# AdaLN modulation work: the prologue's matrix-vector products and their reduction, and the placement of later modulation rows beside the index key and attention phases

A Trainium2 kernel in raw Bass, reviewed for correctness before it was run.

## The reference

~~~python
import math
import jax, jax.numpy as jnp
from jax import lax
import numpy as np
D_MODEL = 2048
BATCH = 1
SEQ = 256
DEPTH = 2
CHUNK = 64
N_MIXERS = 2
N_A = (DEPTH + 1) // 2
N_B = DEPTH // 2
RMS_EPS = 1e-6
A_HEAD = 64
A_HEADS = D_MODEL // A_HEAD
A_DECAY_LORA = max(32, int(round(1.8 * D_MODEL ** 0.5 / 32)) * 32)
A_AAA_LORA = max(32, int(round(1.8 * D_MODEL ** 0.5 / 32)) * 32)
A_MV_LORA = max(32, int(round(1.3 * D_MODEL ** 0.5 / 32)) * 32)
A_GATE_LORA = max(32, int(round(0.6 * D_MODEL ** 0.8 / 32)) * 32)
A_GN_EPS = A_HEAD * 1e-5
B_HEADS = 16
B_HEAD_DIM = 128
B_KV_RANK = 512
B_IDX_HEADS = 8
B_IDX_DIM = 128
TOPK_MAX = 256
Q_BLOCK = 128
B_Q_W = B_HEADS * B_HEAD_DIM
B_QI_W = B_IDX_HEADS * B_IDX_DIM
B_IN_W = B_Q_W + B_KV_RANK + B_QI_W + B_IDX_DIM + B_IDX_HEADS
B_SCALE = B_HEAD_DIM ** -0.5
B_IDX_W_SCALE = (B_IDX_HEADS ** -0.5) * (B_IDX_DIM ** -0.5)
D_FF = ((8 * D_MODEL // 3 + 255) // 256) * 256
kernel_name = 'hybrid_rwkv7_dsa_adaln_encoder'
def _rmsnorm(x):
    xf = x.astype(jnp.float32)
    return (xf * lax.rsqrt(jnp.mean(xf * xf, axis=-1, keepdims=True) + RMS_EPS)).astype(x.dtype)
def _modulate(x, shift, scale):
    return _rmsnorm(x) * (1 + scale[:, None, :]) + shift[:, None, :]
def _rwkv7_scan(r, w, k, v, kk, a):
    B, T, H, N = r.shape
    def step(S, inp):
        r_t, w_t, k_t, v_t, kk_t, a_t = inp
        sa = jnp.einsum('bhij,bhj->bhi', S, -kk_t)
        S = (S * w_t[:, :, None, :]
             + sa[..., None] * (kk_t * a_t)[:, :, None, :]
             + v_t[..., None] * k_t[:, :, None, :])
        y = jnp.einsum('bhij,bhj->bhi', S, r_t)
        return S, y
    xs = tuple(jnp.moveaxis(t, 1, 0) for t in (r, w, k, v, kk, a))
    S0 = jnp.zeros((B, H, N, N), jnp.float32)
    _, ys = lax.scan(step, S0, xs)
    return jnp.moveaxis(ys, 0, 1)
def _rwkv7_mixer(h, v_first, mu, w_rkv, w0, w1, w2, a0, a1, a2, g1, g2,
                 k_k, k_a, r_k, ln_w, ln_b, w_o, vres):
    B, T, D = h.shape
    f32 = jnp.float32
    h_prev = jnp.pad(h, ((0, 0), (1, 0), (0, 0)))[:, :T]
    dx = h_prev - h
    xr, xw, xk, xv, xa, xg = (h + dx * mu[i] for i in range(6))
    r = xr @ w_rkv[0]
    k = xk @ w_rkv[1]
    v = xv @ w_rkv[2]
    w_log = -jax.nn.softplus(-(w0 + jnp.tanh(xw @ w1) @ w2).astype(f32)) - 0.5
    decay = jnp.exp(-jnp.exp(w_log))
    if vres is None:
        v_first = v
    else:
        v0, v1, v2 = vres
        v = v + (v_first - v) * jax.nn.sigmoid(v0 + (xv @ v1) @ v2)
    a = jax.nn.sigmoid((a0 + (xa @ a1) @ a2).astype(f32))
    g = jax.nn.sigmoid(xg @ g1) @ g2
    def heads(t):
        return t.astype(f32).reshape(B, T, A_HEADS, A_HEAD)
    kk = heads(k * k_k)
    kk = kk / jnp.maximum(jnp.linalg.norm(kk, axis=-1, keepdims=True), 1e-12)
    k = k.astype(f32) * (1 + (a - 1) * k_a)
    r_h, k_h, v_h, w_h, a_h = heads(r), heads(k), heads(v), heads(decay), heads(a)
    y = _rwkv7_scan(r_h, w_h, k_h, v_h, kk, a_h)
    mean = jnp.mean(y, axis=-1, keepdims=True)
    var = jnp.mean(jnp.square(y - mean), axis=-1, keepdims=True)
    y = ((y - mean) * lax.rsqrt(var + A_GN_EPS)).reshape(B, T, D) * ln_w + ln_b
    bonus = jnp.sum(r_h * k_h * r_k, axis=-1, keepdims=True) * v_h
    y = (y + bonus.reshape(B, T, D)) * g
    return y.astype(h.dtype) @ w_o, v_first
def _dsa_mixer(h, w_in, kv_norm, kidx_norm, w_uk, w_uv, w_o):
    B, T, D = h.shape
    f32 = jnp.float32
    proj = h @ w_in
    q, c_kv, q_idx, k_idx, w_idx = jnp.split(
        proj, [B_Q_W, B_Q_W + B_KV_RANK, B_Q_W + B_KV_RANK + B_QI_W,
               B_Q_W + B_KV_RANK + B_QI_W + B_IDX_DIM], axis=-1)
    q = q.reshape(B, T, B_HEADS, B_HEAD_DIM)
    c_kv = _rmsnorm(c_kv) * kv_norm
    q_idx = q_idx.reshape(B, T, B_IDX_HEADS, B_IDX_DIM)
    k_idx = _rmsnorm(k_idx) * kidx_norm
    w_idx = w_idx * B_IDX_W_SCALE
    topk = min(TOPK_MAX, T // 4)
    nb = T // Q_BLOCK
    key_pos = jnp.arange(T, dtype=jnp.int32)
    q_pos = key_pos.reshape(nb, Q_BLOCK)
    def to_blocks(t):
        return jnp.moveaxis(t.reshape((B, nb, Q_BLOCK) + t.shape[2:]), 1, 0)
    def block(args):
        q_b, qi_b, wi_b, pos_b = args
        limit = (pos_b // CHUNK + 1) * CHUNK
        rel = jnp.maximum(jnp.einsum('bqhd,bsd->bqhs', qi_b, k_idx), 0)
        score = jnp.einsum('bqh,bqhs->bqs', wi_b, rel).astype(f32)
        admissible = key_pos[None, :] < limit[:, None]
        score = jnp.where(admissible[None], score, -jnp.inf)
        _, sel = lax.top_k(score, topk)
        valid = sel < limit[None, :, None]
        ckv_sel = jax.vmap(lambda kv, ix: kv[ix])(c_kv, sel)
        q_lat = jnp.einsum('bqhd,hdc->bqhc', q_b, w_uk)
        logits = jnp.einsum('bqhc,bqkc->bqhk', q_lat, ckv_sel).astype(f32) * B_SCALE
        logits = jnp.where(valid[:, :, None, :], logits, -jnp.inf)
        p = jax.nn.softmax(logits, axis=-1).astype(h.dtype)
        o_lat = jnp.einsum('bqhk,bqkc->bqhc', p, ckv_sel)
        o = jnp.einsum('bqhc,hcd->bqhd', o_lat, w_uv)
        return o.reshape(B, Q_BLOCK, B_Q_W)
    o = lax.map(block, (to_blocks(q), to_blocks(q_idx), to_blocks(w_idx), q_pos))
    o = jnp.moveaxis(o, 0, 1).reshape(B, T, B_Q_W)
    return o @ w_o
def _swiglu(h, w1, w3, w2):
    return (jax.nn.silu(h @ w1) * (h @ w3)) @ w2
def setup_inputs(seed: int = 0) -> dict:
    key = jax.random.key(seed)
    ks = iter(jax.random.split(key, 40))
    def nrm(shape, scale):
        return scale * jax.random.normal(next(ks), shape, jnp.float32)
    def unif(shape, lo, hi):
        return jax.random.uniform(next(ks), shape, jnp.float32, lo, hi)
    D = D_MODEL
    n_res = N_A - 1
    return {
        'x': nrm((BATCH, SEQ, D), 1.0),
        'c': nrm((BATCH, D), 1.0),
        'ada_w': nrm((DEPTH, D, 6 * D), D ** -0.5),
        'ada_b': nrm((DEPTH, 6 * D), 0.02),
        'a_mu': unif((N_A, 6, D), 0.0, 1.0),
        'a_w_rkv': nrm((N_A, 3, D, D), D ** -0.5),
        'a_w0': unif((N_A, D), -6.0, -1.0),
        'a_w1': nrm((N_A, D, A_DECAY_LORA), D ** -0.5),
        'a_w2': nrm((N_A, A_DECAY_LORA, D), 0.1 * A_DECAY_LORA ** -0.5),
        'a_a0': nrm((N_A, D), 0.1),
        'a_a1': nrm((N_A, D, A_AAA_LORA), D ** -0.5),
        'a_a2': nrm((N_A, A_AAA_LORA, D), 0.5 * A_AAA_LORA ** -0.5),
        'a_v0': nrm((n_res, D), 0.1),
        'a_v1': nrm((n_res, D, A_MV_LORA), D ** -0.5),
        'a_v2': nrm((n_res, A_MV_LORA, D), 0.5 * A_MV_LORA ** -0.5),
        'a_g1': nrm((N_A, D, A_GATE_LORA), D ** -0.5),
        'a_g2': nrm((N_A, A_GATE_LORA, D), A_GATE_LORA ** -0.5),
        'a_k_k': 0.85 + nrm((N_A, D), 0.05),
        'a_k_a': 1.0 + nrm((N_A, D), 0.05),
        'a_r_k': nrm((N_A, A_HEADS, A_HEAD), 0.1),
        'a_ln_w': 1.0 + nrm((N_A, D), 0.05),
        'a_ln_b': nrm((N_A, D), 0.02),
        'a_w_o': nrm((N_A, D, D), D ** -0.5),
        'b_w_in': nrm((N_B, D, B_IN_W), D ** -0.5),
        'b_kv_norm': 1.0 + nrm((N_B, B_KV_RANK), 0.05),
        'b_kidx_norm': 1.0 + nrm((N_B, B_IDX_DIM), 0.05),
        'b_w_uk': nrm((N_B, B_HEADS, B_HEAD_DIM, B_KV_RANK), B_KV_RANK ** -0.5),
        'b_w_uv': nrm((N_B, B_HEADS, B_KV_RANK, B_HEAD_DIM), B_KV_RANK ** -0.5),
        'b_w_o': nrm((N_B, B_Q_W, D), B_Q_W ** -0.5),
        'f_w1': nrm((DEPTH, D, D_FF), D ** -0.5),
        'f_w3': nrm((DEPTH, D, D_FF), D ** -0.5),
        'f_w2': nrm((DEPTH, D_FF, D), D_FF ** -0.5),
        'final_norm': 1.0 + nrm((D,), 0.05),
    }
def reference(x, c, ada_w, ada_b, a_mu, a_w_rkv, a_w0, a_w1, a_w2, a_a0, a_a1, a_a2,
              a_v0, a_v1, a_v2, a_g1, a_g2, a_k_k, a_k_a, a_r_k, a_ln_w, a_ln_b, a_w_o,
              b_w_in, b_kv_norm, b_kidx_norm, b_w_uk, b_w_uv, b_w_o,
              f_w1, f_w3, f_w2, final_norm):
    mod_all = jnp.einsum('bd,lde->lbe', jax.nn.silu(c), ada_w) + ada_b[:, None, :]
    v_first = None
    for i in range(DEPTH):
        shift1, scale1, gate1, shift2, scale2, gate2 = jnp.split(mod_all[i], 6, axis=-1)
        h = _modulate(x, shift1, scale1)
        j = i // N_MIXERS
        if i % N_MIXERS == 0:
            vres = None if j == 0 else (a_v0[j - 1], a_v1[j - 1], a_v2[j - 1])
            y, v_first = _rwkv7_mixer(h, v_first, a_mu[j], a_w_rkv[j], a_w0[j], a_w1[j], a_w2[j],
                                      a_a0[j], a_a1[j], a_a2[j], a_g1[j], a_g2[j],
                                      a_k_k[j], a_k_a[j], a_r_k[j], a_ln_w[j], a_ln_b[j],
                                      a_w_o[j], vres)
        else:
            y = _dsa_mixer(h, b_w_in[j], b_kv_norm[j], b_kidx_norm[j], b_w_uk[j], b_w_uv[j], b_w_o[j])
        x = x + gate1[:, None, :] * y
        h = _modulate(x, shift2, scale2)
        x = x + gate2[:, None, :] * _swiglu(h, f_w1[i], f_w3[i], f_w2[i])
    return _rmsnorm(x) * final_norm
_drawn_inputs = setup_inputs
def setup_inputs(seed=0):
    import zlib
    import numpy as np
    out = dict(_drawn_inputs(seed))
    spreads = {}
    factors = {'a_w1': 6.82, 'a_w2': 7.269, 'a_ln_b': 5.277, 'b_kv_norm': 3.98, 'b_kidx_norm': 3.303}
    for name, (base, spread) in spreads.items():
        noise = np.random.default_rng([zlib.crc32(name.encode()), seed]).standard_normal(out[name].shape)
        drawn = base * np.exp(spread * noise) if base else spread * noise
        out[name] = __import__('jax').numpy.asarray(drawn.astype(out[name].dtype))
    for name, factor in factors.items():
        out[name] = (out[name] * factor).astype(out[name].dtype)
    return out
~~~

## The kernel before

This version passed the check below.

Parts that the change does not touch are left out, as marked.

~~~python
from contextlib import ExitStack
import concourse.bass as bass
from concourse import mybir
P = 128
T = 256
D = 2048
KT = D // P
FF = 5632
FT = FF // P
HD = 64
C = 64
NC = T // C
COLS = 256
UK = 4
UNIT = UK * COLS
RAW, SPL = 8, 4
EARLY = 8
ADA_W, ADA_FIRST = 512, 48
DEC = -0.6065306597126334
NEG = -3.0e38
TAKEN = -3.3e38
BAR = -1.0e30
TOPK = 64
HEADS, KVR, IH = 16, 512, 8
IDX_SCALE = (IH ** -0.5) * (128 ** -0.5)
ATT_SCALE = 128 ** -0.5
RMS_EPS = 1e-6
GN_EPS = HD * 1e-5
F32 = mybir.dt.float32
F32R = mybir.dt.float32r
ALU = mybir.AluOpType
ACT = mybir.ActivationFunctionType
AX = mybir.AxisListType.X
MUL, ADD, SUB, MAX = ALU.mult, ALU.add, ALU.subtract, ALU.max
PV_MU, PV_W0, PV_A0, PV_KK, PV_KA, PV_RK, PV_LNW, PV_LNB, PV_FN = 0, 96, 112, 128, 144, 160, 176, 192, 208
PV_ADA, PV_KVN, PV_KIN, PV_N = 224, 416, 420, 421
LINEAR_ARMED = ("group_taken0", "group_taken1", "hidden", "hid_lo")
HEADS_ARMED = ("logits", "probs", "pturned", "barred_logits", "pT", "vh", "o_lo", "uk_turned", "vhp")
PROLOGUE_ONLY = ("c_loaded", "rows_loaded", "x_loaded", "made", "first_vector", "first_scalar", "first_tensor", "part_added", "first_loaded0", "first_loaded1",
                 "first_loaded2", "first_loaded3", "first_loaded4", "first_loaded5")
BESIDE_MIXING = ("ada_loaded0", "ada_loaded1", "ada_summed", "ada_added", "mod_ready")
ARMED = frozenset(LINEAR_ARMED + HEADS_ARMED)
def one(name):
    return 1 if name in ARMED else 0
def chunks(ap):
    return ap.rearrange("p (c t) -> p c t", c=NC)
class Evac:
    has_pool = False
# ... lines 49 to 58 left out
    def small_out(self, act, i, g, used):
        p = self.p
        act.wait_ge(p.s("unit_used"), i * 8 + used)
        act.wait_ge(p.s(f"group_taken{g}"), i + (self.c0 + 1))
        p.nc.scalar.activation(self.small[:, g], p.ps[:, 2 * g:2 * g + 2, T:2 * T], ACT.Copy).then_inc(p.s(f"small_out{g}"), 1)
    def halves_added(self, dve, i, g, out):
        p = self.p
        dve.wait_ge(p.s(f"small_out{g}"), i + (self.c0 + 1))
        p.nc.vector.tensor_tensor(out, p.ps[:, 2 * g:2 * g + 2, 0:T], self.small[:, g], ADD).then_inc(p.s(f"group_taken{g}"), 1)
class Normed:
# ... lines 69 to 79 left out
    def dve_head(self, dve):
        for piece in (self.shift, self.scale):
            self.p.mod_wait(dve, piece)
        dve.wait_ge(self.p.s("x_added"), self.x0)
        dve.wait_ge(self.p.s("rstd"), self.n0 + 1)
# ... lines 85 to 91 left out
    def high(self, act, k):
        p = self.p
        act.wait_ge(p.s("normed"), self.t0 + k + 1)
        at = 16 * self.shift + k
        p.nc.scalar.activation(p.act_hi[:, k, :], p.nt[:, k % 4, :], ACT.Identity, bias=p.mod[:, at:at + 1]).then_inc(p.s("act_hi"), 1)
    def low(self, dve, k):
        p = self.p
# ... lines 99 to 102 left out
class Mixed:
# ... lines 104 to 125 left out
    def copy(self, act, k, c):
        p = self.p
        act.wait_ge(p.s("mixed"), k + (self.m0 + 1))
        p.nc.scalar.activation(self.hi[:, bass.ds(k, 1), :], p.mixf[:, c:c + 1, :], ACT.Copy).then_inc(p.s("act_hi"), 1)
    def first(self, dve, k):
        if k >= 4:
# ... lines 132 to 285 left out
class Linear:
# ... lines 287 to 432 left out
    def tensor(self, pe):
# ... lines 434 to 437 left out
        def body(i, piece=None, starts=False):
            for g in range(2):
                pe.wait_ge(s(f"group_taken{g}"), i + (self.c0 + 1))
                for q in range(4):
# ... lines 442 to 447 left out
                    if ready and g == 0 and starts:
                        ready.pe_wait(pe, kt * (q + 1))
                    p.multiply(u, kt, kt * q, 4 * kt, COLS, ((0, P), (P, 2 * P)), self.act_src,
                               (2 * g, 2 * g + 1)).then_inc(s("unit_used"), 1)
# ... lines 452 to 465 left out
class Loras:
# ... lines 467 to 470 left out
    def __init__(self, prog, following):
# ... lines 472 to 477 left out
        I = prog.i
        self.w2, self.a2, self.g2 = I["a_w2"][0], I["a_a2"][0], I["a_g2"][0].rearrange("(k p) n -> p k n", p=P)
        self.taken_first, self.groups_taken = len(self.groups) - 8, 3 + len(self.groups)
    def outer(self, u):
        if u < 4:
            return (self.w2 if u < 2 else self.a2)[:, (u % 2) * 1024:(u % 2 + 1) * 1024], (1024,)
        return self.g2[:, :, (u - 4) * 512:(u - 3) * 512], (2, 512)
    def place(self, n):
        if n < self.taken_first:
            return n % 8
# ... lines 488 to 505 left out
    def take(self, act, n):
# ... lines 507 to 510 left out
        if q == 2:
            nc.scalar.activation(self.out(q, t), o, ACT.Copy).then_inc(s("lora_taken"), 1)
            return
        for b in range(2):
# ... lines 515 to 517 left out
    def scalar(self, act):
# ... lines 519 to 525 left out
        act.wait_ge(s("lora_in"), 3)
        nc.scalar.activation(p.lhid[0:96, 1, :], ps[0:96, 5, 0:T], ACT.Copy).then_inc(s("lora_taken"), 1)
        act.wait_ge(s("ada_added"), p.rows_before_mixing)
        for n in range(self.taken_first):
# ... lines 530 to 585 left out
            pe.wait_ge(s("native_used"), self.n0 + units[-1] + 1)
            pe.sem_inc(s("lora_in"), 1)
        for g in range(2):
            pe.wait_ge(s(f"group_taken{g}"), self.c0 + 1)
        for n in range(self.taken_first):
            self.product(pe, n)
class Prologue:
    has_pool = True
    slots = 6
    bank = (7, 5, 4, 6)
    units = [(q, piece, kk) for q in range(4) for kk in range(4) for piece in range(2)]
    last = 2
    vector_done = dict(silu=0, tables=1, x_odd=6, one_more=10, normed=14, h_odd=30)
    scalar_done = dict(sigmoid=0, x_even=1, squared=5, h_even=21)
    ident_made, all_made = 9, 38
    tables = [(0, 96, PV_MU), (1, 128, PV_W0), (2, 96, PV_ADA), (3, 96, PV_ADA + 96), (4, 5, PV_KVN)]
    def __init__(self, prog, mixed, first):
        self.p, self.mixed, self.first_phase = prog, mixed, first
        prog.norms += 1
        prog.ada_sums += 4
        I = prog.i
        rows = [(0, (0, 96), I["a_mu"][0].rearrange("m (k c) -> (m k) c", c=P))]
        for n, name in enumerate(("a_w0", "a_a0", "a_k_k", "a_k_a", "a_r_k", "a_ln_w", "a_ln_b", "final_norm")):
            a = I[name]
# ... lines 610 to 620 left out
        self.rows = rows
    def after_vector(self, eng, what, n):
        eng.wait_ge(self.p.s("first_vector"), self.vector_done[what] + n)
    def after_scalar(self, eng, what, n):
        eng.wait_ge(self.p.s("first_scalar"), self.scalar_done[what] + n)
    def after_turn(self, eng, n):
        eng.wait_ge(self.p.s("first_tensor"), 1 + n)
    def after_part(self, eng, n):
        if n % 2 == 0:
            eng.wait_ge(self.p.s("part_added"), 4 * (n // 2 + 1))
        else:
            eng.wait_ge(self.p.s("first_tensor"), 9 + n // 2 + 1 + 8 * (n >= 3) + 8 * (n >= 5))
    def after_square(self, eng, k):
        eng.wait_ge(self.p.s("first_tensor"), 9 + (1 if k < 8 else 2) + k + 1)
    def pe_wait(self, pe, tiles):
        self.mixed.pe_wait(pe, tiles)
    def sync(self, sp):
        p, s, I = self.p, self.p.s, self.p.i
        view = I["ada_w"][0].rearrange("(p k) n -> p k n", k=KT)
        sp.dma_start(p.sc[:], I["c"].rearrange("b (p k) -> p (b k)", k=KT)).then_inc(s("c_loaded"), 16)
        for t, (r0, r1), a in self.rows:
            sp.dma_start(p.prow[r0:r1, t, :], a).then_inc(s("rows_loaded"), 16)
        sp.dma_start(p.xin[:], I["x"][0].rearrange("(a p) d -> p a d", p=P)).then_inc(s("x_loaded"), 16)
        for n, (q, piece, kk) in enumerate(self.units):
            if n == len(self.units) - self.last:
# ... lines 646 to 650 left out
            sp.dma_start(p.first_ring[n % self.slots].rearrange("p (k n) -> p k n", k=4),
                         view[:, 4 * kk:4 * kk + 4, at:at + 512]).then_inc(s(f"first_loaded{n % self.slots}"), 16)
        for u in range(4, RAW):
            p.load_unit(sp, u, self.first_phase["source"](0, u))
    def pool(self, pool):
        p, nc, s = self.p, self.p.nc, self.p.s
        p.arm(pool, LINEAR_ARMED)
        count = [0]
        def made(ins):
            ins.then_inc(s("made"), 1)
            count[0] += 1
        def wait():
            pool.wait_ge(s("made"), count[0])
        for t, v in ((p.ident, 0.0), (p.ones, 1.0), (p.blk, 0.0), (p.zeros, 0.0)):
            made(nc.gpsimd.memset(t[:], v))
        for n, v in enumerate((RMS_EPS, GN_EPS, 8 * 0.6931471805599453, 0.0)):
            made(nc.gpsimd.memset(p.cst[:, n:n + 1], v))
        wait()
        made(nc.gpsimd.affine_select(out=p.ident[:], in_=p.ident[:], compare_op=ALU.not_equal, fill=1.0, base=0,
                                     pattern=[[-1, P]], channel_multiplier=1))
        assert count[0] == self.ident_made
        wait()
        for h in range(2):
# ... lines 674 to 709 left out
    def scalar(self, act):
        p, nc, s, ps = self.p, self.p.nc, self.p.s, self.p.ps
        act.wait_ge(s("c_loaded"), 16)
        nc.scalar.activation(p.tmp[:, 0, 0:KT], p.sc[:], ACT.Sigmoid).then_inc(s("first_scalar"), 1)
        nc.scalar.preload_act_table_set("natural_log_exp_and_others")
        for n in range(4):
            self.after_turn(act, 2 * n + 1)
            nc.scalar.activation(p.x[:, 4 * n:4 * n + 2, :], ps[:, (2 * n) % 4, :].rearrange("p (m t) -> p m t", m=2),
                                 ACT.Copy).then_inc(s("first_scalar"), 1)
        self.after_vector(act, "silu", 1)
        self.after_scalar(act, "x_even", 4)
        self.after_vector(act, "x_odd", 4)
        for k in range(KT):
            if k >= 2:
                self.after_square(act, k - 2)
            nc.scalar.activation(p.tmp[:, k % 2, :], p.x[:, k, :], ACT.Square).then_inc(s("first_scalar"), 1)
        p.rstd_from_sums(act, 0)
        for q in range(3):
            self.quarter_act(act, q)
    def quarter_act(self, act, q):
        p, nc, s, m = self.p, self.p.nc, self.p.s, self.mixed
        self.after_vector(act, "normed", KT)
        act.wait_ge(s("mod_ready"), q + 1)
        for k in (4 * q, 4 * q + 2):
            nc.scalar.activation(p.hpad[:, k, 1:T + 1], p.hpad[:, k, 1:T + 1], ACT.Identity, scale=p.mod[:, 16 + k:17 + k],
                                 bias=p.mod[:, k:k + 1]).then_inc(s("first_scalar"), 1)
        for k in range(4 * q, 4 * q + 4):
            if k % 2:
                self.after_vector(act, "h_odd", k // 2 + 1)
            else:
                self.after_scalar(act, "h_even", k // 2 + 1)
# ... lines 741 to 744 left out
    def vector(self, dve):
        p, nc, s, ps = self.p, self.p.nc, self.p.s, self.p.ps
        self.after_scalar(dve, "sigmoid", 1)
        nc.vector.tensor_tensor(p.sc[:], p.sc[:], p.tmp[:, 0, 0:KT], MUL).then_inc(s("first_vector"), 1)
        self.after_turn(dve, 0)
        for n, (t, r, at) in enumerate(self.tables):
            nc.vector.tensor_copy(p.pv[:, at:at + r], ps[:, 4 + n // 4, (n % 4) * P:(n % 4) * P + r]).then_inc(s("first_vector"), 1)
        for n in range(4):
            self.after_turn(dve, 2 * n + 2)
            nc.vector.tensor_copy(p.x[:, 4 * n + 2:4 * n + 4, :],
                                  ps[:, (2 * n + 1) % 4, :].rearrange("p (m t) -> p m t", m=2)).then_inc(s("first_vector"), 1)
        self.after_vector(dve, "tables", 5)
        nc.vector.tensor_scalar(p.omu[:], p.pv[:, PV_MU:PV_MU + 96], -1.0, 1.0, MUL, ADD)
        nc.vector.tensor_scalar(p.omka[:], p.pv[:, PV_KA:PV_KA + 16], -1.0, 1.0, MUL, ADD)
        for piece in range(1, 12, 3):
            at = slice(PV_ADA + 16 * piece, PV_ADA + 16 * piece + 16)
            nc.vector.tensor_scalar(p.pv[:, at], p.pv[:, at], 1.0, None, ADD).then_inc(s("first_vector"), 1)
        self.after_vector(dve, "one_more", 4)
        nc.vector.memset(p.hpad[:, :, 0:1], 0.0)
# ... lines 764 to 767 left out
        for k in range(KT):
            nc.vector.tensor_tensor(p.hpad[:, k, 1:T + 1], p.x[:, k, :], p.rstd[:], MUL).then_inc(s("first_vector"), 1)
        dve.wait_ge(s("made"), self.all_made)
        for n in range(6, 8, 2):
            self.add_part(dve, n)
# ... lines 773 to 777 left out
    def add_part(self, dve, n):
        p, nc, s = self.p, self.p.nc, self.p.s
        q, piece, kk = self.units[n]
        slot, row = n % self.slots, 2 * n
        dve.wait_ge(s(f"first_loaded{slot}"), 16 * (n // self.slots + 1))
        acc = p.ada_acc[:, q * 512:(q + 1) * 512]
        for r in range(4):
            at = p.first_ring[slot][:, r * 512:(r + 1) * 512]
            scale = p.sc[:, 4 * kk + r:4 * kk + r + 1]
            if kk == 0 and r == 0:
                self.after_vector(dve, "silu", 1)
                nc.vector.tensor_scalar(acc, at, scale, None, MUL).then_inc(s("part_added"), 1)
            else:
                dve.wait_ge(s("part_added"), row + r)
                nc.vector.scalar_tensor_tensor(acc, at, scale, acc, MUL, ADD).then_inc(s("part_added"), 1)
    def quarter_dve(self, dve, q):
        p, nc, s, m = self.p, self.p.nc, self.p.s, self.mixed
        dve.wait_ge(s("ada_summed"), q + 1)
        for piece in range(2):
            at = 16 * piece + 4 * q
            last = nc.vector.tensor_tensor(p.mod[:, at:at + 4], p.ps[:, self.bank[q], 4 * piece:4 * piece + 4],
                                           p.pv[:, PV_ADA + at:PV_ADA + at + 4], ADD)
        last.then_inc(s("mod_ready"), 1)
        if q == 3:
            dve.sem_inc(s("ada_added"), 32)
        self.after_vector(dve, "normed", KT)
        dve.wait_ge(s("mod_ready"), q + 1)
        for k in (4 * q + 1, 4 * q + 3):
            nc.vector.tensor_scalar(p.hpad[:, k, 1:T + 1], p.hpad[:, k, 1:T + 1], p.mod[:, 16 + k:17 + k], p.mod[:, k:k + 1], MUL,
                                    ADD).then_inc(s("first_vector"), 1)
        for k in range(4 * q, 4 * q + 4):
            m.first(dve, k)
            if k > 4 * q:
                m.low(dve, k - 1)
        m.low(dve, 4 * q + 3)
    def part(self, pe, n):
        p, nc, s = self.p, self.p.nc, self.p.s
        q, piece, kk = self.units[n]
        slot = n % self.slots
        if n % 8 == 1:
            self.after_vector(pe, "silu", 1)
            if q == 3:
                pe.wait_ge(s("ln_ms"), 1)
            elif q:
                self.after_vector(pe, "tables", 5)
            nc.tensor.matmul(p.ps[:, self.bank[q], 0:8], p.ones[:], p.zeros[:], start=True, stop=False, skip_group_check=True)
        pe.wait_ge(s(f"first_loaded{slot}"), 16 * (n // self.slots + 1))
        for r in range(4):
            for m in range(4):
                last = nc.tensor.matmul(p.ps[:, self.bank[q], 4 * piece + m:4 * piece + m + 1],
                                        p.first_ring[slot][:, r * 512 + m * P:r * 512 + (m + 1) * P], p.sc[:, 4 * kk + r:4 * kk + r + 1],
                                        start=False, stop=False, skip_group_check=True)
        last.then_inc(s("first_tensor"), 1)
        if n % 8 == 7:
            self.after_part(pe, n - 1)
            for m in range(4):
                last = nc.tensor.matmul(p.ps[:, self.bank[q], m:m + 1], p.ada_acc[:, q * 512 + m * P:q * 512 + (m + 1) * P], p.ones[:, 0:1],
                                        start=False, stop=True, skip_group_check=True)
            last.then_inc(s("ada_summed"), 1)
    def squares(self, pe, ks):
        p, nc, s = self.p, self.p.nc, self.p.s
        for k in ks:
            self.after_scalar(pe, "squared", k + 1)
            nc.tensor.matmul(p.ps[:, 6, 0:T], p.ones[:], p.tmp[:, k % 2, :], start=k == 0,
                             stop=k == KT - 1).then_inc(s("first_tensor"), 1)
    def tensor(self, pe):
        p, nc, s, ps = self.p, self.p.nc, self.p.s, self.p.ps
        pe.wait_ge(s("made"), self.ident_made)
        pe.wait_ge(s("rows_loaded"), 16 * len(self.rows))
        for n, (t, r, at) in enumerate(self.tables):
            last = nc.tensor.transpose(ps[:, 4 + n // 4, (n % 4) * P:(n % 4) * P + r], p.prow[0:r, t, :], p.ident[0:r, 0:r])
        last.then_inc(s("first_tensor"), 1)
        pe.wait_ge(s("x_loaded"), 16)
        for n in range(8):
            if n >= 4:
                if n % 2 == 0:
                    self.after_scalar(pe, "x_even", n // 2 - 1)
                else:
                    self.after_vector(pe, "x_odd", n // 2 - 1)
            for mm in range(2):
                for a in range(2):
                    last = nc.tensor.transpose(ps[:, n % 4, (2 * mm + a) * P:(2 * mm + a + 1) * P],
                                               p.xin[:, a, (2 * n + mm) * P:(2 * n + mm + 1) * P], p.ident[:])
            last.then_inc(s("first_tensor"), 1)
        for n in range(1, len(self.units) - self.last, 2):
            self.part(pe, n)
            if n in (1, 3):
                self.squares(pe, range(8) if n == 1 else range(8, KT))
                if n == 3:
                    self.after_square(pe, KT - 1)
                    pe.sem_inc(s("sum_square"), 1)
    def last_quarter_act(self, act):
        self.quarter_act(act, 3)
    def last_quarter_dve(self, dve):
        for n in range(len(self.units) - self.last, len(self.units), 2):
            self.add_part(dve, n)
        self.quarter_dve(dve, 3)
    def last_quarter_pe(self, pe):
        for n in range(len(self.units) - self.last + 1, len(self.units), 2):
            self.part(pe, n)
class IndexKey:
    has_pool = True
    def __init__(self, prog, following):
        self.p, self.following = prog, following
        self.s0, self.p0 = prog.split_units, prog.pairs
        prog.split_units += 8
        prog.pairs += 1
        self.n = 2 * 136
    def sync(self, sp):
        p = self.p
        sp.wait_ge(p.s("cleared"), 1)
        for u in range(RAW):
            sp.wait_ge(p.s("unit_split"), self.s0 + u + 1)
            p.load_unit(sp, u, self.following["source"](0, u))
    def scalar(self, act):
        p = self.p
        act.wait_ge(p.s("cleared"), 1)
        for u in range(RAW):
            p.split_hi(act, 0, u, self.s0, self.p0, self.n)
        act.wait_ge(p.s("unit_used"), self.s0 + 8)
        p.nc.scalar.activation(p.small_beside_proj[:, 0], p.ps[:, 4:6, T:2 * T], ACT.Copy).then_inc(p.s("key_small"), 1)
    def vector(self, dve):
        p = self.p
        dve.wait_ge(p.s("cleared"), 1)
        for u in range(RAW):
            p.split_lo(dve, 0, u, self.s0, self.n)
        dve.wait_ge(p.s("key_small"), 1)
        p.nc.vector.tensor_tensor(p.kiw[:], p.ps[:, 4:6, 0:T], p.small_beside_proj[:, 0], ADD).then_inc(p.s("kiw"), 1)
    def tensor(self, pe):
        p = self.p
        pe.wait_ge(p.s("cleared"), 1)
        for u in range(RAW):
            pe.wait_ge(p.s("unit_split"), self.s0 + u + 1)
            p.multiply(u, 2, 2 * u, KT, 136, ((0, P), (8, 136)), p.act, (4, 5)).then_inc(p.s("unit_used"), 1)
    def pool(self, pool):
        pool.sem_inc(self.p.s("cleared"), 1)
class Attention:
    has_pool = False
    width = (P, T)
    parts = (slice(0, P), slice(P, P + T))
    jobs = [(qt, h) for h in range(IH) for qt in range(2)]
    def __init__(self, prog):
        self.p = prog
        self.n = HEADS // 2
        self.units = prog.split_units
    def at(self, eng, name, i, j):
        eng.wait_ge(self.p.s(name), i * 2 + (j + 1 + one(name)))
    def past(self, eng, name, i):
        eng.wait_ge(self.p.s(name), i * 2 + 1)
    def pe_wait(self, pe, tiles):
        pe.wait_ge(self.p.s("o_lo"), tiles + 1)
    def sync(self, sp):
        p, s, A = self.p, self.p.s, self.p.A
        sp.wait_ge(s("proj_done"), 1)
        sp.wait_ge(s("unit_used"), self.units)
# ... lines 933 to 939 left out
    def scalar(self, act):
# ... lines 941 to 957 left out
        for kt in range(2):
            act.wait_ge(s("ckv_turned"), kt + 1)
            nc.scalar.activation(p.ckvt[:, kt, :], ps[:, kt, :], ACT.Copy).then_inc(s("ckvt"), 1)
        for n, (qt, h) in enumerate(self.jobs):
            act.wait_ge(s("rel"), n + 1)
# ... lines 963 to 965 left out
        def queries(i):
            for j in range(2):
                self.past(act, "logits", i)
                nc.scalar.activation(A[j]["qc"][:].unsqueeze(1), p.proj[:, bass.ds(i * 2 + j, 1), :], ACT.Copy).then_inc(s("qc"), 1)
        def turned(i):
            for j in range(2):
                self.at(act, "uk_turned", i, j)
                nc.scalar.activation(A[j]["ukT"][:].rearrange("p c d -> p (c d)"), ps[:, 4 * j, :], ACT.Copy).then_inc(s("ukT"), 1)
        def keys(i):
            for j in range(2):
                self.at(act, "khp", i, j)
                nc.scalar.activation(A[j]["kh"][:], ps[:, 4 * j + 1, 0:T], ACT.Copy).then_inc(s("kh"), 1)
        def values(i):
            for j in range(2):
                self.at(act, "vhp", i, j)
                nc.scalar.activation(A[j]["vh"][:].rearrange("p k d -> p (k d)"), ps[:, 4 * j + 2, 0:T], ACT.Copy).then_inc(s("vh"), 1)
        def body(i, more):
            if more:
                queries(i + 1)
                turned(i + 1)
            for j in range(2):
                b = A[j]
                self.at(act, "negmax", i, j)
                self.past(act, "probs", i)
                for qt in range(2):
                    last = nc.scalar.activation(b["lgf"][:, self.parts[qt]], b["lgf"][:, self.parts[qt]], ACT.Exp, bias=b["st"][:, 2 + qt:3 + qt],
                                                scale=ATT_SCALE, accum_out=b["st"][:, 4 + qt:5 + qt])
                last.then_inc(s("exps"), 1)
            if more:
                keys(i + 1)
            for j in range(2):
                self.at(act, "pturned", i, j)
                nc.scalar.activation(A[j]["pT"][:].rearrange("p k q -> p (k q)"), ps[:, 4 * j, 0:3 * P], ACT.Copy).then_inc(s("pT"), 1)
            for j in range(2):
                self.at(act, "outp", i, j)
                nc.scalar.activation(p.hid_hi[:, bass.ds(i * 2 + j, 1), :], ps[:, 4 * j + 1:4 * j + 2, 0:T], ACT.Copy).then_inc(s("o_hi"), 1)
            if more:
                values(i + 1)
# ... lines 1004 to 1010 left out
    def vector(self, dve):
# ... lines 1012 to 1042 left out
                nc.vector.max(p.top8[:, qt, :], src).then_inc(s("top8"), 1)
            for qt in range(2):
                src = (p.wrk if n else p.sco)[:, qt, 0:width[qt]]
                dve.wait_ge(s("top8"), 2 * n + qt + 1)
                nc.vector.match_replace(p.wrk[:, qt, 0:width[qt]], p.top8[:, qt, :], src, TAKEN).then_inc(s("taken"), 1)
        for qt in range(2):
            dve.wait_ge(s("taken"), TOPK // 4 - 1 + qt)
            nc.vector.tensor_scalar(barr[qt], p.wrk[:, qt, 0:width[qt]], TAKEN, BAR, ALU.not_equal, MUL).then_inc(s("barred"), 1)
        dve.wait_ge(s("barred"), 2)
        with dve.Fori(0, self.n) as i:
            for j in range(2):
                b = A[j]
                self.at(dve, "logits", i, j)
                self.past(dve, "probs", i)
                nc.vector.tensor_tensor(b["lgf"][:], ps[:, 4 * j + 3, 0:3 * P], p.barr[:], ADD).then_inc(s("barred_logits"), 1)
                self.at(dve, "barred_logits", i, j)
                for qt in range(2):
                    last = nc.vector.reduce_max(b["st"][:, qt:qt + 1], b["lgf"][:, self.parts[qt]], AX)
                last.then_inc(s("maxes"), 1)
# ... lines 1062 to 1068 left out
                self.past(dve, "pturned", i)
                for qt in range(2):
                    last = nc.vector.tensor_scalar(b["prf"][:, self.parts[qt]], b["lgf"][:, self.parts[qt]], b["st"][:, 6 + qt:7 + qt], None, MUL)
                last.then_inc(s("probs"), 1)
            for j in range(2):
                self.at(dve, "o_hi", i, j)
                m = bass.ds(i * 2 + j, 1)
                nc.vector.tensor_tensor(p.hid_lo[:, m, :], ps[:, 4 * j + 1:4 * j + 2, 0:T], p.hid_hi[:, m, :].bitcast(F32),
                                        SUB).then_inc(s("o_lo"), 1)
    def tensor(self, pe):
        p, nc, s, ps, A = self.p, self.p.nc, self.p.s, self.p.ps, self.p.A
        for n, c in enumerate((4, 0, 1, 2, 3)):
            pe.wait_ge(s("isq"), n + 1)
            nc.tensor.matmul(ps[:, 6 + c // 4, 0:T], p.ones[:], p.tmp[:, n % 2, :], start=c % 4 == 0,
                             stop=c >= 3).then_inc(s("isq_used"), 1)
        pe.wait_ge(s("iln"), 2)
        for qt in range(2):
            last = nc.tensor.transpose(ps[:, 7, qt * P:(qt + 1) * P], p.kiw[:, 1, qt * P:(qt + 1) * P], p.ident[:])
        last.then_inc(s("wq_turned"), 1)
        for kt in range(2):
            for c in range(4):
# ... lines 1090 to 1157 left out
class Final:
# ... lines 1159 to 1161 left out
    def scalar(self, act):
        p = self.p
        p.rstd_from_sums(act, self.n0)
        for k in range(0, KT, 2):
            act.wait_ge(p.s("out_turned"), k + 1)
            p.nc.scalar.activation(p.fin[:, :, k * P:(k + 1) * P], p.ps[:, k % 4, 0:T].rearrange("p (a n) -> p a n", a=2),
                                   ACT.Copy).then_inc(p.s("out_even"), 1)
    def vector(self, dve):
        p, nc, s = self.p, self.p.nc, self.p.s
# ... lines 1171 to 1206 left out
class Program:
# ... lines 1208 to 1231 left out
    def s(self, name):
        if name not in self.sems:
            self.sems[name] = self.nc.alloc_semaphore(name)
# ... lines 1235 to 1242 left out
    def layout(self):
        nc = self.nc
        at = [16512]
        def place(name, shape, dt=F32, offset=None):
            size = 4
            for n in shape[1:]:
# ... lines 1249 to 1273 left out
        two = lambda name: place(name, [P, 2, HD])[0]
        self.m_XE, self.m_BF, self.m_A = two("m_XE"), two("m_BF"), two("m_A")
        self.carry, _ = place("carry", [P, T])
        self.pv, _ = place("pv", [P, PV_N])
        self.omu, _ = place("omu", [P, 96])
        self.omka, _ = place("omka", [P, 16])
        self.mod, _ = place("mod", [P, 192])
        self.sc, _ = place("sc", [P, KT])
        self.cst, _ = place("cst", [P, 4])
        self.zeros, _ = place("zeros", [P, 8])
        self.rstd, _ = place("rstd", [P, T])
        self.tmp, _ = place("tmp", [P, 2, T])
        assert at[0] <= 229368, at[0]
        v = lambda name, shape, off, dt=F32: place(name, shape, dt, off)[0]
        self.xin = v("xin", [P, 2, D], o_act)
        self.prow = v("prow", [P, 5, P], o_u)
        self.square = {n: v(f"square_{n}", [P, P], o_act2 + 512 * k) for k, n in enumerate(("Xd", "D", "A1", "A2", "B", "F", "E"))}
        self.hpad = v("hpad", [P, KT, T + 1], o_u)
        self.mixf = v("mixf", [P, 4, T], o_u + 16448)
# ... lines 1293 to 1355 left out
        self.ps = self.ctx.enter_context(nc.psum_tensor("ps", [P, 8, 512], F32))
        self.scr = nc.dram_tensor("scr", [6, KT, P, T], F32, kind="Internal").ap()
# ... lines 1358 to 1377 left out
    def split_hi(self, act, i, u, s0, p0, n):
        act.wait_ge(self.s(f"unit_loaded{u}"), i * 16 + 16 * (p0 + 1))
        v = s0 + u - SPL + 1
        if not (isinstance(i, int) and i * 8 + v <= 0):
            act.wait_ge(self.s("unit_used"), i * 8 + v)
        self.nc.scalar.activation(self.whi[:, u % SPL, 0:n], self.raw[:, u, 0:n], ACT.Copy).then_inc(self.s("hi_ready"), 1)
    def split_lo(self, dve, i, u, s0, n):
        dve.wait_ge(self.s("hi_ready"), i * 8 + (s0 + u + 1))
        self.nc.vector.tensor_tensor(self.wlo[:, u % SPL, 0:n], self.raw[:, u, 0:n],
                                     self.whi[:, u % SPL, 0:n].bitcast(F32), SUB).then_inc(self.s("unit_split"), 1)
    def multiply(self, u, kt, k0, ktotal, cols, blocks, src, banks):
# ... lines 1389 to 1397 left out
        return last
    def ada_load(self, sp, src, slot):
        dst = self.ada_ring[:, slot]
        if len(src.shape) == 3:
            dst = dst.rearrange("p (k n) -> p k n", k=src.shape[1])
        sp.dma_start(dst, src).then_inc(self.s(f"ada_loaded{slot}"), 16)
    def ada_rows(self, a, step=0):
        layer, q = divmod(a // 16, 6)
        return self.i["ada_w"][layer].rearrange("(p k) n -> p k n", k=KT)[:, bass.ds(step + a % 16, 1), q * D:(q + 1) * D].rearrange("p k n -> p (k n)")
    def ada_stream(self, sp, a, r, j):
        sp.wait_ge(self.s("ada_added"), r * 2 + (a + j - 1))
        self.ada_load(sp, self.ada_rows(a, r * 2 + j), j % 2)
    def ada_zero(self, dve):
        self.ada_zeros += 1
        self.nc.vector.memset(self.ada_acc[:], 0.0).then_inc(self.s("ada_zeroed"), 1)
        dve.wait_ge(self.s("ada_zeroed"), self.ada_zeros)
    def ada_add(self, dve, a, r, j):
        dve.wait_ge(self.s(f"ada_loaded{j % 2}"), r * 16 + 16 * ((a - 32 + j) // 2 + 1))
        dve.wait_ge(self.s("ada_added"), r * 2 + (a + j))
        self.nc.vector.scalar_tensor_tensor(self.ada_acc[:], self.ada_ring[:, j % 2, :], self.sc[:, bass.ds(r * 2 + (a % 16 + j), 1)],
                                            self.ada_acc[:], MUL, ADD).then_inc(self.s("ada_added"), 1)
    def take_piece(self, piece):
        self.ada_sums += 1
        return piece, self.ada_sums
    def ada_sum(self, pe, piece, n):
        pe.wait_ge(self.s("ada_added"), 16 * (piece + 1))
        if n > 1:
            pe.wait_ge(self.s("mod_ready"), n - 1)
        for m in range(KT):
            last = self.nc.tensor.matmul(self.ps[:, 7, m:m + 1], self.ada_acc[:, m * P:(m + 1) * P], self.ones[:, 0:1],
                                         start=True, stop=True)
        last.then_inc(self.s("ada_summed"), 1)
    def ada_finish(self, dve, piece, n):
        dve.wait_ge(self.s("ada_summed"), n)
# ... lines 1432 to 1473 left out
    def rwkv(self, loras):
        nc, s, ps, R = self.nc, self.mixing_sem, self.ps, self.R
        H = (slice(0, HD), slice(HD, P))
        LEFT, RIGHT = slice(0, T), slice(T, 2 * T)
# ... lines 1478 to 1491 left out
        L = KT // 2
        W = ADA_W
        PER = D // W
        LOADS = KT // PER
        MS = W // P
# ... lines 1497 to 1856 left out
        def tensor(pe):
# ... lines 1858 to 1952 left out
            def stage_C(i, q, post, more):
                for c in range(NC):
# ... lines 1955 to 1962 left out
                    for j in range(2):
# ... lines 1964 to 1976 left out
                        if c == 1 and j == 0:
                            pe.wait_ge(s("mod_ready"), i + (sums0 + 1))
                        pe.wait_ge(s("R"), i * 8 + (2 * c + j + 1))
                        go()
# ... lines 1981 to 1997 left out
                    if c == 0:
                        pe.wait_ge(s("ada_row"), i * KT + KT)
                        for m in range(MS):
                            last = nc.tensor.matmul(ps[:, 3, T + m:T + m + 1], self.ada_acc[:, m * P:(m + 1) * P],
                                                    self.ones[:, 0:1], start=True, stop=True)
                        last.then_inc(s("ada_summed"), 1)
            gate = loras.taken_first
            for n in range(4):
# ... lines 2006 to 2028 left out
    def ffn(self, layer, pieces, following):
        I = self.i
# ... lines 2031 to 2050 left out
        return linears
    def ffn_first(self, layer):
        w1, w3 = (self.i[n][layer].rearrange("(k p) n -> p k n", p=P) for n in ("f_w1", "f_w3"))
        def up(i, u):
# ... lines 2055 to 2057 left out
    def build(self):
        I = self.i
# ... lines 2060 to 2085 left out
        self.nc.clear_and_free_semaphores([self.sems.pop(n) for n in sorted(local)])
        hid = self.hid
        w_in = I["b_w_in"][0]
        dsa_in = dict(source=self.unit_sources(w_in[:, 0:3584]), size=UNIT)
        tail_view = w_in.rearrange("(k p) n -> p k n", p=P)
        dsa_tail = dict(source=lambda i, u: (tail_view[:, 2 * u:2 * u + 2, 3584:3720], (2, 136)))
        b_w_o = dict(source=self.unit_sources(I["b_w_o"][0]))
        phases = [Linear(self, w_o, 4, self.ffn_first(0), hid, None, AddGated(self, 2, True), [(0, 4, 80)], first_loaded=EARLY)]
        phases += self.ffn(0, [[(0, 4, 88), (4, 8, 96)], [(0, 4, 104)], [(0, 8, 112)], [(0, 4, 128)],
                               [(0, 4, 136), (4, 6, 144)], [(0, 4, 148)]], dsa_in)
        phases.append(Linear(self, dsa_in, 7, dsa_tail, self.act, Normed(self, 6, 7), ToProj(self), [(0, 2, 156), (2, 7, 160)]))
        phases.append(IndexKey(self, b_w_o))
        self.cgs_of_proj = self.cgs + 1
        heads = Attention(self)
        phases.append(heads)
        phases.append(Linear(self, b_w_o, 4, self.ffn_first(1), hid, None, AddGated(self, 8, True), [(0, 3, 170)], ready=heads))
        phases += self.ffn(1, [[(0, 8, 176)]] + [()] * 5, None)
        phases.append(Final(self))
        self.together(*phases)
INPUTS = ["x", "c", "ada_w", "ada_b", "a_mu", "a_w_rkv", "a_w0", "a_w1", "a_w2", "a_a0", "a_a1", "a_a2", "a_g1", "a_g2",
          "a_k_k", "a_k_a", "a_r_k", "a_ln_w", "a_ln_b", "a_w_o", "b_w_in", "b_kv_norm", "b_kidx_norm", "b_w_uk",
          "b_w_uv", "b_w_o", "f_w1", "f_w3", "f_w2", "final_norm"]
def build(nc, ins, out, stop=99):
    with ExitStack() as ctx:
        p = Program(nc, ctx, ins, out)
# ... lines 2111 to 2113 left out
def kernel(**inputs):
# ... lines 2115 to 2119 left out
    for name in INPUTS:
        a = np.ascontiguousarray(inputs[name])
        arrays["in_" + name] = a
        aps[name] = nc.dram_tensor("in_" + name, a.shape, mybir.dt.from_np(a.dtype), kind="ExternalInput").ap()
    out = nc.dram_tensor("out", (1, T, D), F32, kind="ExternalOutput").ap()
# ... lines 2125 to 2128 left out
~~~

## The change

The prologue's PE share of the modulation product now streams the weights as the moving operand, with one column of `p.sc` stationary. It accumulates a [1, 512] row, which ScalarE copies out and K=1 matmuls turn back into columns; this replaces sixteen one-column matmuls per unit and the zeroing matmul. Rows 160 to 175 of the later modulation pieces move into the attention loop, loaded from the ACT queue and added by VectorE. Piece 9 is summed in the index-key phase, so the neighbouring linears carry less of this work.

~~~diff
--- before.py
+++ after.py
@@ -35,9 +35,9 @@
 PV_MU, PV_W0, PV_A0, PV_KK, PV_KA, PV_RK, PV_LNW, PV_LNB, PV_FN = 0, 96, 112, 128, 144, 160, 176, 192, 208
 PV_ADA, PV_KVN, PV_KIN, PV_N = 224, 416, 420, 421
 LINEAR_ARMED = ("group_taken0", "group_taken1", "hidden", "hid_lo")
 HEADS_ARMED = ("logits", "probs", "pturned", "barred_logits", "pT", "vh", "o_lo", "uk_turned", "vhp")
-PROLOGUE_ONLY = ("c_loaded", "rows_loaded", "x_loaded", "made", "first_vector", "first_scalar", "first_tensor", "part_added", "first_loaded0", "first_loaded1",
+PROLOGUE_ONLY = ("c_loaded", "rows_loaded", "x_loaded", "made", "first_vector", "first_scalar", "first_tensor", "part_added", "row_out", "first_loaded0", "first_loaded1",
                  "first_loaded2", "first_loaded3", "first_loaded4", "first_loaded5")
 BESIDE_MIXING = ("ada_loaded0", "ada_loaded1", "ada_summed", "ada_added", "mod_ready")
 ARMED = frozenset(LINEAR_ARMED + HEADS_ARMED)
 def one(name):
@@ -591,14 +591,14 @@
             self.product(pe, n)
 class Prologue:
     has_pool = True
     slots = 6
-    bank = (7, 5, 4, 6)
+    rows_bank, sums_bank = (7, 5, 7, 5), 4
     units = [(q, piece, kk) for q in range(4) for kk in range(4) for piece in range(2)]
     last = 2
     vector_done = dict(silu=0, tables=1, x_odd=6, one_more=10, normed=14, h_odd=30)
     scalar_done = dict(sigmoid=0, x_even=1, squared=5, h_even=21)
-    ident_made, all_made = 9, 38
+    ident_made, all_made = 8, 37
     tables = [(0, 96, PV_MU), (1, 128, PV_W0), (2, 96, PV_ADA), (3, 96, PV_ADA + 96), (4, 5, PV_KVN)]
     def __init__(self, prog, mixed, first):
         self.p, self.mixed, self.first_phase = prog, mixed, first
         prog.norms += 1
@@ -660,9 +660,9 @@
             ins.then_inc(s("made"), 1)
             count[0] += 1
         def wait():
             pool.wait_ge(s("made"), count[0])
-        for t, v in ((p.ident, 0.0), (p.ones, 1.0), (p.blk, 0.0), (p.zeros, 0.0)):
+        for t, v in ((p.ident, 0.0), (p.ones, 1.0), (p.blk, 0.0)):
             made(nc.gpsimd.memset(t[:], v))
         for n, v in enumerate((RMS_EPS, GN_EPS, 8 * 0.6931471805599453, 0.0)):
             made(nc.gpsimd.memset(p.cst[:, n:n + 1], v))
         wait()
@@ -727,8 +727,9 @@
         for q in range(3):
             self.quarter_act(act, q)
     def quarter_act(self, act, q):
         p, nc, s, m = self.p, self.p.nc, self.p.s, self.mixed
+        self.row_out(act, q)
         self.after_vector(act, "normed", KT)
         act.wait_ge(s("mod_ready"), q + 1)
         for k in (4 * q, 4 * q + 2):
             nc.scalar.activation(p.hpad[:, k, 1:T + 1], p.hpad[:, k, 1:T + 1], ACT.Identity, scale=p.mod[:, 16 + k:17 + k],
@@ -794,9 +795,9 @@
         p, nc, s, m = self.p, self.p.nc, self.p.s, self.mixed
         dve.wait_ge(s("ada_summed"), q + 1)
         for piece in range(2):
             at = 16 * piece + 4 * q
-            last = nc.vector.tensor_tensor(p.mod[:, at:at + 4], p.ps[:, self.bank[q], 4 * piece:4 * piece + 4],
+            last = nc.vector.tensor_tensor(p.mod[:, at:at + 4], p.ps[:, self.sums_bank, 4 * piece:4 * piece + 4],
                                            p.pv[:, PV_ADA + at:PV_ADA + at + 4], ADD)
         last.then_inc(s("mod_ready"), 1)
         if q == 3:
             dve.sem_inc(s("ada_added"), 32)
@@ -813,28 +814,36 @@
     def part(self, pe, n):
         p, nc, s = self.p, self.p.nc, self.p.s
         q, piece, kk = self.units[n]
         slot = n % self.slots
-        if n % 8 == 1:
-            self.after_vector(pe, "silu", 1)
-            if q == 3:
-                pe.wait_ge(s("ln_ms"), 1)
-            elif q:
-                self.after_vector(pe, "tables", 5)
-            nc.tensor.matmul(p.ps[:, self.bank[q], 0:8], p.ones[:], p.zeros[:], start=True, stop=False, skip_group_check=True)
+        if kk == 0:
+            self.after_vector(pe, "tables", 5)
+            if q >= 2:
+                pe.wait_ge(s("row_out"), q - 1)
         pe.wait_ge(s(f"first_loaded{slot}"), 16 * (n // self.slots + 1))
         for r in range(4):
-            for m in range(4):
-                last = nc.tensor.matmul(p.ps[:, self.bank[q], 4 * piece + m:4 * piece + m + 1],
-                                        p.first_ring[slot][:, r * 512 + m * P:r * 512 + (m + 1) * P], p.sc[:, 4 * kk + r:4 * kk + r + 1],
-                                        start=False, stop=False, skip_group_check=True)
+            last = nc.tensor.matmul(p.ps[0:1, self.rows_bank[q], :], p.sc[:, 4 * kk + r:4 * kk + r + 1],
+                                    p.first_ring[slot][:, r * 512:(r + 1) * 512], start=kk == 0 and r == 0, stop=kk == 3 and r == 3)
         last.then_inc(s("first_tensor"), 1)
-        if n % 8 == 7:
-            self.after_part(pe, n - 1)
-            for m in range(4):
-                last = nc.tensor.matmul(p.ps[:, self.bank[q], m:m + 1], p.ada_acc[:, q * 512 + m * P:q * 512 + (m + 1) * P], p.ones[:, 0:1],
-                                        start=False, stop=True, skip_group_check=True)
-            last.then_inc(s("ada_summed"), 1)
+    def row_out(self, act, q):
+        p = self.p
+        self.after_part(act, 8 * q + 7)
+        if q:
+            act.wait_ge(p.s("ada_summed"), q)
+        p.nc.scalar.activation(p.stg[1][0:1].rearrange("p a t -> p (a t)"), p.ps[0:1, self.rows_bank[q], :], ACT.Copy).then_inc(p.s("row_out"), 1)
+    def sums(self, pe, q):
+        p, nc, s = self.p, self.p.nc, self.p.s
+        row = p.stg[1][0:1].rearrange("p a t -> p (a t)")
+        self.after_part(pe, 8 * q + 6)
+        if q:
+            pe.wait_ge(s("mod_ready"), q)
+        for m in range(4):
+            nc.tensor.matmul(p.ps[:, self.sums_bank, m:m + 1], p.ada_acc[:, q * 512 + m * P:q * 512 + (m + 1) * P], p.ones[:, 0:1],
+                             start=True, stop=True)
+        pe.wait_ge(s("row_out"), q + 1)
+        for m in range(4):
+            last = nc.tensor.matmul(p.ps[:, self.sums_bank, 4 + m:5 + m], row[:, m * P:(m + 1) * P], p.ones[0:1, 0:1], start=True, stop=True)
+        last.then_inc(s("ada_summed"), 1)
     def squares(self, pe, ks):
         p, nc, s = self.p, self.p.nc, self.p.s
         for k in ks:
             self.after_scalar(pe, "squared", k + 1)
@@ -860,8 +869,10 @@
                                                p.xin[:, a, (2 * n + mm) * P:(2 * n + mm + 1) * P], p.ident[:])
             last.then_inc(s("first_tensor"), 1)
         for n in range(1, len(self.units) - self.last, 2):
             self.part(pe, n)
+            if n % 8 == 1 and n > 1:
+                self.sums(pe, n // 8 - 1)
             if n in (1, 3):
                 self.squares(pe, range(8) if n == 1 else range(8, KT))
                 if n == 3:
                     self.after_square(pe, KT - 1)
@@ -874,16 +885,18 @@
         self.quarter_dve(dve, 3)
     def last_quarter_pe(self, pe):
         for n in range(len(self.units) - self.last + 1, len(self.units), 2):
             self.part(pe, n)
+        self.sums(pe, 3)
 class IndexKey:
     has_pool = True
     def __init__(self, prog, following):
         self.p, self.following = prog, following
         self.s0, self.p0 = prog.split_units, prog.pairs
         prog.split_units += 8
         prog.pairs += 1
         self.n = 2 * 136
+        self.rows, prog.rows_done = prog.take_piece(prog.rows_done), None
     def sync(self, sp):
         p = self.p
         sp.wait_ge(p.s("cleared"), 1)
         for u in range(RAW):
@@ -902,14 +915,16 @@
         for u in range(RAW):
             p.split_lo(dve, 0, u, self.s0, self.n)
         dve.wait_ge(p.s("key_small"), 1)
         p.nc.vector.tensor_tensor(p.kiw[:], p.ps[:, 4:6, 0:T], p.small_beside_proj[:, 0], ADD).then_inc(p.s("kiw"), 1)
+        p.ada_finish(dve, *self.rows)
     def tensor(self, pe):
         p = self.p
         pe.wait_ge(p.s("cleared"), 1)
         for u in range(RAW):
             pe.wait_ge(p.s("unit_split"), self.s0 + u + 1)
             p.multiply(u, 2, 2 * u, KT, 136, ((0, P), (8, 136)), p.act, (4, 5)).then_inc(p.s("unit_used"), 1)
+        p.ada_sum(pe, *self.rows)
     def pool(self, pool):
         pool.sem_inc(self.p.s("cleared"), 1)
 class Attention:
     has_pool = False
@@ -919,8 +934,10 @@
     def __init__(self, prog):
         self.p = prog
         self.n = HEADS // 2
         self.units = prog.split_units
+        self.rows = 160
+        prog.rows_done = 10
     def at(self, eng, name, i, j):
         eng.wait_ge(self.p.s(name), i * 2 + (j + 1 + one(name)))
     def past(self, eng, name, i):
         eng.wait_ge(self.p.s(name), i * 2 + 1)
@@ -985,8 +1002,9 @@
                 turned(i + 1)
             for j in range(2):
                 b = A[j]
                 self.at(act, "negmax", i, j)
+                p.ada_stream(act, self.rows, i, j)
                 self.past(act, "probs", i)
                 for qt in range(2):
                     last = nc.scalar.activation(b["lgf"][:, self.parts[qt]], b["lgf"][:, self.parts[qt]], ACT.Exp, bias=b["st"][:, 2 + qt:3 + qt],
                                                 scale=ATT_SCALE, accum_out=b["st"][:, 4 + qt:5 + qt])
@@ -1048,8 +1066,9 @@
         for qt in range(2):
             dve.wait_ge(s("taken"), TOPK // 4 - 1 + qt)
             nc.vector.tensor_scalar(barr[qt], p.wrk[:, qt, 0:width[qt]], TAKEN, BAR, ALU.not_equal, MUL).then_inc(s("barred"), 1)
         dve.wait_ge(s("barred"), 2)
+        p.ada_zero(dve)
         with dve.Fori(0, self.n) as i:
             for j in range(2):
                 b = A[j]
                 self.at(dve, "logits", i, j)
@@ -1074,10 +1093,12 @@
                 self.at(dve, "o_hi", i, j)
                 m = bass.ds(i * 2 + j, 1)
                 nc.vector.tensor_tensor(p.hid_lo[:, m, :], ps[:, 4 * j + 1:4 * j + 2, 0:T], p.hid_hi[:, m, :].bitcast(F32),
                                         SUB).then_inc(s("o_lo"), 1)
+                p.ada_add(dve, self.rows, i, j)
     def tensor(self, pe):
         p, nc, s, ps, A = self.p, self.p.nc, self.p.s, self.p.ps, self.p.A
+        p.mod_wait(pe, 9)
         for n, c in enumerate((4, 0, 1, 2, 3)):
             pe.wait_ge(s("isq"), n + 1)
             nc.tensor.matmul(ps[:, 6 + c // 4, 0:T], p.ones[:], p.tmp[:, n % 2, :], start=c % 4 == 0,
                              stop=c >= 3).then_inc(s("isq_used"), 1)
@@ -1279,9 +1300,8 @@
         self.omka, _ = place("omka", [P, 16])
         self.mod, _ = place("mod", [P, 192])
         self.sc, _ = place("sc", [P, KT])
         self.cst, _ = place("cst", [P, 4])
-        self.zeros, _ = place("zeros", [P, 8])
         self.rstd, _ = place("rstd", [P, T])
         self.tmp, _ = place("tmp", [P, 2, T])
         assert at[0] <= 229368, at[0]
         v = lambda name, shape, off, dt=F32: place(name, shape, dt, off)[0]
@@ -2091,15 +2111,15 @@
         dsa_tail = dict(source=lambda i, u: (tail_view[:, 2 * u:2 * u + 2, 3584:3720], (2, 136)))
         b_w_o = dict(source=self.unit_sources(I["b_w_o"][0]))
         phases = [Linear(self, w_o, 4, self.ffn_first(0), hid, None, AddGated(self, 2, True), [(0, 4, 80)], first_loaded=EARLY)]
         phases += self.ffn(0, [[(0, 4, 88), (4, 8, 96)], [(0, 4, 104)], [(0, 8, 112)], [(0, 4, 128)],
-                               [(0, 4, 136), (4, 6, 144)], [(0, 4, 148)]], dsa_in)
-        phases.append(Linear(self, dsa_in, 7, dsa_tail, self.act, Normed(self, 6, 7), ToProj(self), [(0, 2, 156), (2, 7, 160)]))
+                               [(0, 4, 136), (4, 6, 144)], ()], dsa_in)
+        phases.append(Linear(self, dsa_in, 7, dsa_tail, self.act, Normed(self, 6, 7), ToProj(self), [(1, 7, 148)]))
         phases.append(IndexKey(self, b_w_o))
         self.cgs_of_proj = self.cgs + 1
         heads = Attention(self)
         phases.append(heads)
-        phases.append(Linear(self, b_w_o, 4, self.ffn_first(1), hid, None, AddGated(self, 8, True), [(0, 3, 170)], ready=heads))
+        phases.append(Linear(self, b_w_o, 4, self.ffn_first(1), hid, None, AddGated(self, 8, True), ready=heads))
         phases += self.ffn(1, [[(0, 8, 176)]] + [()] * 5, None)
         phases.append(Final(self))
         self.together(*phases)
 INPUTS = ["x", "c", "ada_w", "ada_b", "a_mu", "a_w_rkv", "a_w0", "a_w1", "a_w2", "a_a0", "a_a1", "a_a2", "a_g1", "a_g2",
~~~

## The check

The check is the build for the chip, then a run in the instruction-level simulator with its race detector on. The run must end, and the outputs must be finite and agree with the reference within bounds. The ways it can end:

A. it passes
B. a data race: two accesses to the same memory (SBUF, PSUM or DRAM) that nothing orders, a PSUM bank conflict among them
C. a semaphore race: a wait that different increments can meet, or an increment or clear that is not ordered with a wait and can change what the wait sees
D. deadlock or hang: instructions wait on each other for ever, whether the build finds the cycle, the simulator stops, or the run times out
E. NaN or inf turns up in an output or on the way
F. wrong values: finite, but they differ from the reference by more than the check allows
G. a read of memory that was never written or still holds another tile's data, or an access out of bounds
H. the build refuses the kernel: no space, an operand or instruction that the hardware rules do not allow, or a check of the builder such as low-precision accumulation
I. the chip stops the program with an error

## The review, before the run

**Row accumulation, banks 7 and 5.** Each quarter issues 16 matmuls into `ps[0:1, rows_bank[q], :]`, with start only at `kk == 0 and r == 0` and stop only at `kk == 3 and r == 3`. That is one group per bank, 512 fp32 wide, exactly one bank. Squares use bank 6, x turns 0–3 and sums bank 4, so no `first_mm` clears an open group.
- Bank 5 held table 4, and `after_vector(pe, "tables", 5)` closes that.
- Reuse at q=2 and q=3 waits for `row_out` >= 1 and >= 2, which are the copies of rows 0 and 1.

**Counts.** `first_tensor` still rises once per part: 1 + 8 + 16 squares + 16 parts = 41. `after_part(act, 8q+7)` gives 29, 33, 37, 41, which matches. `part_added` for unit 8q+6 is 16(q+1), the four DVE units of that quarter.

**`stg[1]` row.**
- ACT writes after `ada_summed >= q`, so the PE has read the previous row. The PE reads after `row_out >= q+1`.
- The first linear's DVE write to `stg[1]` comes after `quarter_dve(3)`, which waited for `ada_summed` 4.
- Its placement is not visible. It must coexist with act, `hpad` and the raw units in the first linear. Overlap with a `first_ring` slot is the remaining possibility.

**Bank 4.** The tables are read before part 1. Each later `sums` waits `mod_ready >= q`, so the DVE read is over. Every column is a single start/stop matmul, as in `ada_sum`. Columns 0–3 are shift and 4–7 scale, as `quarter_dve` reads them. The removed `ln_ms` wait protected bank 6, which this product no longer uses.

**Deadlock in the prologue.**
- `sums(0)` follows part 9. It needs DVE unit 6 and ACT's `row_out(0)`, which needs only part 7. The load of unit 15 needs part 9, already issued.
- `sums(1)` and `sums(2)` need quarters 0 and 1 from DVE and ACT, and these need only earlier sums.
- The last quarter adds an ACT-to-PE dependency, `row_out >= 4`. ACT must reach `last_quarter_act` before waiting on PE work behind `last_quarter_pe`. The old code already needed ACT's tiles 12–15 before unit 3, and only units 0–3 are loaded before the last two parts. The call sites are not shown.

**`zeros` removal.** Memsets before the select are 3 + 4 = 7, plus one gives `ident_made` 8; 38 becomes 37. The only visible use of `p.zeros` is gone.

**Row schedule.** `(4, 6, 144)` ends at row 147. `(1, 7, 148)` gives six trips, 148–159. Attention gives 8 trips × 2, 160–175. Then 176 follows. The piece ends on trip 7 of 7, so it is left in `rows_done` for IndexKey. `Linear` must handle a leading gap (lo = 1), and its segment code is not shown.

**IndexKey and bank 7.** `ada_sum` waits `ada_added >= 160` and the previous `mod_ready`; its own multiplies use banks 4 and 5. Attention's first bank 7 matmul follows `p.mod_wait(pe, 9)`. `ada_zero` on DVE follows `ada_finish`, hence the PE's read of `ada_acc`.

**Attention stream.**
- Trip i, slot j is loaded after `ada_added >= 2i+159+j`, the row two before, added in trip i-1 before `negmax` of trip i. No cycle.
- DVE waits `ada_loaded` >= 16(65+i), which is the load count per slot for rows 32 to 160+2i.
- SP's row 176 waits for row 174's add, so loads from the two queues cannot satisfy each other's waits.
- `ada_acc` already stayed live across attention in the old version. `ada_ring` must not overlap attention's buffers, and that layout is hidden.
- Piece 10's sum in bank 7 waits `ada_added >= 176`, after DVE's last logits read.

**Numerics.** The row uses the same fp32 products, and the K=1 matmul by 1.0 only transposes.

Least trusted: the last-quarter handshake through `stg[1]`, together with the unseen aliasing of `stg` and `ada_ring`.

A 79%, B 6%, C 2%, D 5%, E 1%, F 3%, G 1%, H 3%, I 0%.

Forecast: A

## The result

The version passed the check. It also gave the right result on a Trainium2 chip.

## Why

The simulator run passed and the chip result was right. No run with a part left out is shown, so the slips below are reasoned from the code and are not run.

**The row handshake in the prologue.** In `quarter_act`, ScalarE first runs `self.row_out(act, q)` and only afterwards `act.wait_ge(s("mod_ready"), q + 1)`. On the PE, `sums` waits for `row_out` at q + 1 and then raises `ada_summed`. `quarter_dve` on VectorE waits for `ada_summed` at q + 1 and then raises `mod_ready`. The chain runs one way: ScalarE, PE, VectorE, ScalarE. Had the copy stood after the `mod_ready` wait, ScalarE would wait for VectorE, VectorE for the PE and the PE for ScalarE, for ever.

**The two row banks.** `rows_bank` alternates 7 and 5. The PE calls `part(9)` before `sums(0)`, so quarter 1 may start while ScalarE still copies row 0 out of bank 7. It starts in bank 5, so the two do not meet.
- Bank 7 is written again in unit 17. By then `sums(0)`, run after unit 9, has waited for `row_out` at 1.
- The explicit `pe.wait_ge(s("row_out"), q - 1)` states the same order again.
- With one bank for all rows and the wait unchanged, unit 9 would write the bank while ScalarE could still be reading row 0.

**The staging row and bank 4.** ScalarE overwrites `p.stg[1]` after `ada_summed` at q. The preceding quarter's `mod_ready` wait already implies that. From quarter 1 on, the PE rewrites bank 4 only after `mod_ready` at q, raised by VectorE's last read of it.

**Start flags.** A row group opens only at `kk == 0 and r == 0`. The PSUM page says that such a matmul clears the written bits of the whole bank in the quadrants it writes. On a chip, a second start inside the quarter would have dropped the earlier partial sums and given wrong values without an error. No other group is open in bank 7 or 5 during a row in the code shown.

**Counts.** `made` loses one increment, and 9 and 38 become 8 and 37. A stale 9 would fail `assert count[0] == self.ident_made`. `ada_summed` still rises four times in the prologue, which keeps `prog.ada_sums += 4` true.

**Bank 7 between the index key and attention.** VectorE raises `kiw` before `p.ada_finish(dve, *self.rows)`, so `kiw` does not cover the read of piece 9's sums. Attention's first matmul has c = 4 and writes bank 6 + 1 = 7. The added `p.mod_wait(pe, 9)`, whose body is left out, is there to put that write after the read. Without it, only the producer of `isq` could order the two, and its code is left out.

**Rows 160 to 175.** Eight trips of two rows give exactly 16.
- The load of row 160 + 2i + j waits for `ada_added` at 159 + 2i + j, so row 158 + 2i + j, the last user of that slot, has been added.
- VectorE waits for 16(65 + i) on either slot. Row 160 is the 65th load of slot 0, counted from row 32, so the counts agree.
- ScalarE reaches the load after `negmax` of the same trip, when VectorE has finished the adds of the trip before. The load's wait therefore needs nothing that VectorE does later in that trip, and it closes no cycle.
- A row 176 load issued through `ada_stream` waits for row 174's add, so one load at a time counts on each semaphore although two queues issue them.

**Not settled.** The call sites of the last quarter, the addresses of `stg`, `ada_ring` and `first_ring`, the body of `mod_wait` and `Linear`'s handling of `(1, 7, 148)` are left out. The pass shows that they hold together, not which line does it. Nothing shown measures speed.

## On a chip

The check counts a PSUM bank conflict as a fault. On the chip, the PSUM page says, two engines on one bank and quadrant at once are not arbitrated: an error is raised, and reads near the edge of such an overlap can be wrong even without it. Here the chip result was right, which agrees with the orderings in the code, but one right result does not prove every interleaving.

## The review in hindsight

The forecast was right. Three steps support it: recounting `first_tensor` to 29, 33, 37 and 41 against `after_part`, matching 16(65 + i) to the loads per slot, and noting that "Attention's first bank 7 matmul follows `p.mod_wait(pe, 9)`".

The deadlock argument was thinner than it should have been. It says that `sums(1)` and `sums(2)` "need quarters 0 and 1 from DVE and ACT, and these need only earlier sums". For these two it leaves out that `sums(q)` also needs the head of quarter q on ScalarE, which it had named for `sums(0)`. This needs `self.row_out(act, q)` to stand before the `mod_ready` wait inside `quarter_act`, which it does, and both lines were visible.

For the last quarter it found the new dependency of the PE on ScalarE, and rightly said that the call sites are not shown. The statement that the first linear's VectorE write to `stg[1]` comes after `quarter_dve(3)` rests on no visible line.

## What to carry to other kernels

When a change routes one engine's result through a second engine and back, draw the cycle of waits for one trip and check that the new copy stands before that engine's own wait on the final result. When work moves into another phase, list the PSUM banks that both use and find the wait between the last read and the next write; a semaphore raised just before the read does not cover it. When loads on one semaphore that are waited for one by one move to a second queue, show that one load at a time counts on it: the DMA page says that two in flight can fill each other's count.
